# Two attention layers, causal pooling and gated feed-forward on one core

A Trainium2 kernel in raw Bass, and a series of changes to it. Each change is traced through the code, then its result is given.

The kernel keeps the activations `X` in SBUF and runs two attention layers, a pooling stage and a gated feed-forward, each in two column halves of 512. Every engine has a Python-side queue; `do` appends one piece of work that raises the engine's semaphore by one, and the token it returns is what later work waits on. Weights stream by DMA into three `WR` slots and are split by the Scalar, Vector and GpSimd engines into high and low parts in six `WS` slots, which `products` multiplies into PSUM banks with three matmuls per tile. Each `Norm` gathers squares in `PY`, sums them through bank 7 and has `spread` write the row factors into a PSUM bank for the Vector engine to read. Generators interleave this work, and `free`, `bank_free`, `spl_free` and `toks` hold the tokens of the last accesses to each buffer.

## The inputs

The reference program's inputs, by name, type and shape:

~~~text
x: float32 [1, 1024, 1024]
mem: float32 [1, 256, 1024]
norm_gain: float32 [2, 1024]
mem_norm_gain: float32 [1024]
w_in_even: float32 [1, 1024, 3584]
w_out_even: float32 [1, 1536, 1024]
q_norm_a: float32 [1, 64]
k_norm_a: float32 [1, 64]
sink_b: float32 [1, 8]
rel_bias: float32 [32, 8]
w_in_odd: float32 [1, 1024, 5120]
w_out_odd: float32 [1, 1536, 1024]
rpb_c: float32 [1, 16, 15, 31]
w_mem_kv: float32 [2, 1024, 1024]
final_norm_gain: float32 [1024]
norm_mix_g_2: float32 [1, 1024]
norm_ffn_g_2: float32 [1, 1024]
pool_w_2: float32 [1, 4, 256, 256]
pool_b_2: float32 [1, 1024]
pool_scale_2: float32 [1, 1024]
s5_lam_re_2: float32 [0, 64, 64]
s5_lam_im_2: float32 [0, 64, 64]
s5_log_dt_2: float32 [0, 64]
s5_b_re_2: float32 [0, 64, 64, 16]
s5_b_im_2: float32 [0, 64, 64, 16]
s5_c_re_2: float32 [0, 64, 16, 64]
s5_c_im_2: float32 [0, 64, 16, 64]
s5_d_2: float32 [0, 1024]
s5_w_out_2: float32 [0, 1024, 2048]
s5_b_out_2: float32 [0, 2048]
lru_w_in_2: float32 [0, 1024, 2048]
lru_conv_w_2: float32 [0, 4, 1024]
lru_conv_b_2: float32 [0, 1024]
lru_w_a_2: float32 [0, 4, 256, 256]
lru_b_a_2: float32 [0, 1024]
lru_w_x_2: float32 [0, 4, 256, 256]
lru_b_x_2: float32 [0, 1024]
lru_lam_2: float32 [0, 1024]
lru_w_out_2: float32 [0, 1024, 1024]
sb_w_qkv_2: float32 [0, 1024, 3072]
sb_q_g_2: float32 [0, 64]
sb_k_g_2: float32 [0, 64]
sb_w_o_2: float32 [0, 1024, 1024]
ffn_w_in_2: float32 [1, 1024, 5632]
ffn_conv_w_2: float32 [1, 3, 5632]
ffn_conv_b_2: float32 [1, 5632]
ffn_w_out_2: float32 [1, 2816, 1024]
~~~

## The kernel

This version passes the check below. Parts that the changes do not touch are left out, as marked.

~~~python
import math
from contextlib import ExitStack
import numpy as np
import concourse.bass as bass
from concourse import mybir
F = mybir.dt.float32
R = mybir.dt.float32r
ALU = mybir.AluOpType
ACT = mybir.ActivationFunctionType
AX = mybir.AxisListType
S = 1024
DM = 1024
MEM = 256
EPS = 1e-6
NEG = -1e30
HID = 2816
HT_TILES = HID // 128
RPITCH = 64
C_G0, C_G1, C_MEMG, C_FING, C_MIXG, C_FFNG, C_POOLB, C_POOLS = (8 * i for i in range(8))
C_CB = 64
C_CW = C_CB + 2 * HT_TILES
NCOL = C_CW + 3 * 2 * HT_TILES
class Engine:
    def __init__(self, name, sem):
        self.name, self.sem, self.count, self.queue, self.seen = name, sem, 0, [], {}
    def wait(self, *tokens):
        for t in tokens:
# ... lines 28 to 33 left out
            if self.seen.get(id(sem), 0) < value:
                self.seen[id(sem)] = value
                self.queue.append(lambda e, s=sem, v=value: e.wait_ge(s, v))
    def do(self, fn, *tokens):
        self.wait(*tokens)
        self.count += 1
        self.queue.append(lambda e, f=fn, s=self.sem: f(e).then_inc(s, 1))
        return (self.sem, self.count)
    def run(self, e):
        for f in self.queue:
            f(e)
class Chunk:
    def __init__(self, heads, wide, q_slot, slots, qk, maxima, exps, plan, turn, values, finish, release, after):
        self.heads, self.wide, self.q_slot, self.slots = heads, wide, q_slot, slots
        self.qk, self.maxima, self.exps, self.plan, self.turn = qk, maxima, exps, plan, turn
# ... lines 49 to 55 left out
    def __init__(self, sem):
        self.sem, self.count = sem, 0
def dma(eng, dsem, out, in_, *tokens):
    eng.wait(*tokens)
    dsem.count += 16
    eng.queue.append(lambda e: e.dma_start(out, in_).then_inc(dsem.sem, 16))
    return (dsem.sem, dsem.count)
def build(nc, d):
    ctx = ExitStack()
    with ctx:
        def sb(name, shape, dt=F):
            return ctx.enter_context(nc.sbuf_tensor(name, shape, dt))
        def sem(name):
            return ctx.enter_context(nc.semaphore(name))
        HT = sb("HT", [128, 2, 8, S], R)
        X = sb("X", [128, 8, S])
        YB = sb("YB", [128, 256])
        NRAW, NSPL = 3, 6
        WR = sb("WR", [128, NRAW, 512])
        WS = sb("WS", [128, NSPL, 2, 256], R)
        QKV = sb("QKV", [128, 16384], R)
        PY = sb("PY", [128, 3584])
        P = PY[:, 0:2048].rearrange("p (a n) -> p a n", a=2)
        YS = PY[:, 2048:3584].rearrange("p (a n) -> p a n", a=3)
        PT = sb("PT", [128, 2, 2, 512], R)
        F1 = sb("F1", [128, 512])
        SG = sb("SG", [128, S])
        EO = sb("EO", [128, 3072])
        ID = sb("ID", [128, 128])
        ON = sb("ON", [128, 1])
        MH = sb("MH", [128, 1])
        COL = sb("COL", [128, NCOL])
        CM = sb("CM", [128, 64])
        ST = sb("ST", [128, 8, 4])
        RD = sb("RD", [128, 2, 2, 2])
        SK = sb("SK", [128, 8])
        PCT = sb("PCT", [128, 4, 16])
        RB = sb("RB", [33, 8])
        SS = sb("SS", [128, 16])
        SM = sb("SM", [128, 16])
        PSB = sb("PSB", [128, 8])
        PS = ctx.enter_context(nc.psum_tensor("PS", [128, 8, 512], F))
        B_S, B_PT, B_O, B_X = 2, 4, 6, 7
        GQ = EO[:, 2944:3072].rearrange("p (a f) -> p a f", a=2)
# ... lines 100 to 108 left out
        def f32(ap):
            return ap.bitcast(F)
        PE, ACTE, DVE, POOL, SP = (Engine(n, sem("s_" + n)) for n in ("pe", "act", "dve", "pool", "sp"))
# ... lines 112 to 118 left out
        d_vec, d_bias, d_tab, d_out, d_mkv = (DmaSem(sem(n)) for n in ("d_vec", "d_bias", "d_tab", "d_out", "d_mkv"))
        def last(engine):
            return (engine.sem, engine.count)
        MX = EO[:, 0:2048].rearrange("p (c n) -> p c n", c=8)
# ... lines 123 to 140 left out
        raw_tok, spl_tok, raw_reads = {}, {}, {}
        def add_units(us):
            first, tiles = len(subs), []
            for pieces, kn, n in us:
                per = 256 // n if n <= 256 else 1
                for k in range(0, kn, per):
                    m = min(per, kn - k)
                    subs.append((len(units), k * n, m * n, k + m == kn))
                    tiles.append(m)
                units.append(pieces)
            return first, tiles
# ... lines 152 to 155 left out
        def split_sub(i):
# ... lines 157 to 160 left out
            slot, w = u % NRAW, i % NSPL
            hi = ACTE.do(lambda e: e.activation(WS[:, w, 0, 0:n], WR[:, slot, o:o + n], ACT.Copy),
                         raw_tok[u], spl_free[w])
            lo = (DVE if i < state["both"] and i % 3 else POOL).do(lambda e: e.tensor_tensor(WS[:, w, 1, 0:n], WR[:, slot, o:o + n],
                                                   f32(WS[:, w, 0, 0:n]), ALU.subtract),
                         hi, raw_tok[u], spl_free[w])
            spl_tok[i] = [hi, lo]
            raw_reads.setdefault(u, []).extend([hi, lo])
            if end:
                raw_free[slot] = raw_reads[u]
        def ahead(i):
            while state["split"] < min(i + NSPL - 1, len(subs)):
                split_sub(state["split"])
                state["split"] += 1
        def w_cols(src, k0, kn, cols):
            n = sum(c[1] for c in cols)
            def pieces(slot):
                v = WR[:, slot, 0:kn * n].rearrange("p (k n) -> p k n", n=n)
                at, out = 0, []
                for c, m in cols:
                    out.append((v[:, :, at:at + m],
                                src[128 * k0:128 * (k0 + kn), c:c + m].rearrange("(k p) n -> p k n", p=128)))
                    at += m
                return out
            return pieces, kn, n
        def w_rows(src, tiles, c0):
            def pieces(slot):
                out = []
                for k, runs in enumerate(tiles):
                    at = 0
                    for r, m in runs:
                        out.append((WR[at:at + m, slot, 128 * k:128 * k + 128], src[r:r + m, c0:c0 + 128]))
                        at += m
                return out
            return pieces, len(tiles), 128
        def products(first, tiles, final, out, rhs, rtok, out_free):
            k0, t, total = 0, None, sum(tiles)
            for j, m in enumerate(tiles):
                if final:
                    ahead(first + j)
                elif j == 0:
                    ahead(first)
                w = (first + j) % NSPL
                sides = [rhs(k0 + k) for k in range(m)]
                def mms(e, k0=k0, w=w, sides=sides):
                    for k, (rh, rl) in enumerate(sides):
                        wh, wl = WS[:, w, 0, 128 * k:128 * k + 128], WS[:, w, 1, 128 * k:128 * k + 128]
                        e.matmul(out, wh, rh, start=k0 + k == 0, stop=False)
                        e.matmul(out, wh, rl, start=False, stop=False)
                        x = e.matmul(out, wl, rh, start=False, stop=k0 + k == total - 1)
                    return x
                t = PE.do(mms, spl_tok[first + j], out_free if j == 0 else None, [rtok(k0 + k) for k in range(m)])
                if final:
                    spl_free[w] = [t]
                k0 += m
                if j < len(tiles) - 1:
                    yield
            return t
        class Norm:
            def __init__(self, src, n, stat, base, bank, second=None):
                self.src, self.n, self.stat, self.bank, self.second = src, n, stat, bank, second
                self.key = f"ACC{base}"
                self.acc = [PY[:, base:base + n], PY[:, 1024 + base:1024 + base + n]]
                self.prev = [None, None]
                self.token = None
            def feed(self, c, t_in):
                n = self.n
                for j in range(1 if self.second is None else 2):
                    acc, scale = self.acc[j], 1.0 if j == 0 else COL[:, self.second + c:self.second + c + 1]
                    if c == 0:
                        self.prev[j] = ACTE.do(lambda e, acc=acc, scale=scale: e.activation(acc, self.src(c), ACT.Square, scale=scale),
                                               t_in, t_c, free.get(self.key))
                        continue
                    i = counter["ys"] % 3
                    counter["ys"] += 1
                    T = YS[:, i, 0:n]
                    sq = ACTE.do(lambda e, T=T, scale=scale: e.activation(T, self.src(c), ACT.Square, scale=scale), t_in, t_c, free.get(f"YS{i}"))
                    self.prev[j] = DVE.do(lambda e, T=T, acc=acc: e.tensor_tensor(acc, acc, T, ALU.add), sq, self.prev[j])
                    free[f"YS{i}"] = [self.prev[j]]
            def close(self):
                nt, stat = self.n // 128, self.stat
                both = self.second is not None
                def sums(e):
                    for j in range(2 if both else 1):
                        for t in range(nt):
                            m = e.matmul(PS[:, B_X, 4 * j + t:4 * j + t + 1], self.acc[j][:, 128 * t:128 * t + 128], ON[:, :],
                                         start=True, stop=True)
                    return m
                mm = PE.do(sums, self.prev, t_on, bank_free[B_X])
                free[self.key] = [mm]
                half = MH[:, 0:1].to_broadcast([128, nt])
                v = DVE.do(lambda e: e.tensor_scalar(stat[:, 0:nt], PS[:, B_X, 0:nt], 1.0 / DM, EPS, ALU.mult, ALU.add), mm, free.get("STAT"))
                r = POOL.do(lambda e: e.tensor_tensor(stat[:, 4:4 + nt], stat[:, 0:nt], half, ALU.pow), v, t_mh)
                if both:
                    v = DVE.do(lambda e: e.scalar_tensor_tensor(out=stat[:, 8:12], in0=PS[:, B_X, 4:8], scalar=1.0 / DM, in1=stat[:, 4:8],
                                                                op0=ALU.mult, op1=ALU.mult), r)
                    v2 = DVE.do(lambda e: e.tensor_tensor(stat[:, 8:12], stat[:, 8:12], stat[:, 4:8], ALU.mult), v)
                    v2 = DVE.do(lambda e: e.tensor_scalar(stat[:, 8:12], stat[:, 8:12], EPS, None, ALU.add), v2)
                    r = POOL.do(lambda e: e.tensor_tensor(stat[:, 12:16], stat[:, 8:12], half, ALU.pow), v2, t_mh)
                    r = DVE.do(lambda e: e.tensor_tensor(stat[:, 12:16], stat[:, 12:16], stat[:, 4:8], ALU.mult), r)
                bank_free[B_X] = [v]
                yield
                yield
                banks = [(self.bank, 4)] + ([(self.bank + 2, 12)] if both else [])
                def spread(e):
                    for b, o in banks:
                        for t in range(nt):
                            m = e.matmul(PS[:, b, 128 * t:128 * t + 128], stat[:, o + t:o + t + 1].to_broadcast([128, 128]),
                                         ID[:, :], start=True, stop=True)
                    return m
                self.token = PE.do(spread, r, t_c, [bank_free[b] for b, _ in banks])
                free["STAT"] = [self.token]
        def norm_split(norm, col, dst, t_dst, t_in, ring, row):
            n = norm.n
            for c in range(8):
                k, T = ring[c % len(ring)]
                T = T[:, 0:n]
                t = DVE.do(lambda e, c=c, T=T: e.scalar_tensor_tensor(
                    out=T, in0=norm.src(c), scalar=COL[:, col + c:col + c + 1], in1=PS[:, norm.bank, 0:n],
                    op0=ALU.mult, op1=ALU.mult), norm.token, free.get(k), t_c, t_in[c])
                hi = ACTE.do(lambda e, c=c, T=T: e.activation(dst(0, c), T, ACT.Copy), t, t_dst)
                lo_on = (POOL, DVE)[c % 2]
                lo = lo_on.do(lambda e, c=c, T=T: e.tensor_tensor(dst(1, c), T, f32(dst(0, c)), ALU.subtract), hi, t_dst)
                free[k] = [hi, lo]
                row.append([hi, lo])
                yield
            bank_free[norm.bank] = [t]
        def half_of(n):
            return lambda c: X[:, c, 512 * n:512 * n + 512]
        def ht_half(n):
            return lambda part, c: HT[:, part, c, 512 * n:512 * n + 512]
        tasks, done, deferred = [], {}, []
        cursor = {"task": 0, "gen": None, "at": 0}
        def step_deferred():
            for g in list(deferred):
                if next(g, "end") == "end":
                    deferred.remove(g)
        def pump():
            if cursor["gen"] is None:
                if cursor["task"] >= len(tasks):
                    if deferred:
                        step_deferred()
                        return True
                    return False
                cursor["gen"], cursor["at"] = tasks[cursor["task"]][1](), 0
            cursor["at"] += 1
            if next(cursor["gen"], "end") == "end":
                done[tasks[cursor["task"]][0]] = True
                cursor["task"] += 1
                cursor["gen"], cursor["at"] = None, 0
            step_deferred()
            return True
# ... lines 313 to 317 left out
        def run_dense():
            while pump():
                pass
        def run_upto(n):
            while cursor["task"] < n:
                pump()
            while deferred:
                step_deferred()
        def proj(name, us, evac, rhs, rtok, width=S, apart=False, only=None):
            first, tiles = add_units(us)
            w = min(width, 512)
            nh = width // w
            def half(n):
                bank = counter["bank"] % 2
                counter["bank"] += 1
                t = yield from products(first, tiles, n == nh - 1 or only is not None, PS[:, bank, 0:w],
                                        lambda k: rhs(k, n * w, n * w + w), lambda k: rtok(n, k), bank_free[bank])
                toks["rhs_done"] = [t]
                g = evac(n, PS[:, bank, 0:w], t, bank)
                if g is not None:
                    next(g, None)
                    deferred.append(g)
            def gen():
                for n in range(nh):
                    yield from half(n)
                    if n < nh - 1:
                        yield
            if apart:
                for n in range(nh):
                    tasks.append((f"{name}:{n}", lambda n=n: half(n), len(tiles)))
            elif only is not None:
                tasks.append((name, lambda: half(only), len(tiles)))
            else:
                tasks.append((name, gen, nh * len(tiles)))
        def hi_of(hi, src, scale, t, *waits):
            return ACTE.do(lambda e: e.activation(hi, src, ACT.Copy, scale=scale), t, *waits)
        def lo_of(lo, src, hi, scale, t, *waits):
            if scale == 1.0:
# ... lines 356 to 361 left out
        HALF = (slice(0, 64), slice(64, 128))
# ... lines 363 to 418 left out
        def evac_gate(key):
# ... lines 420 to 428 left out
            return evac
        def evac_x(oc):
            def evac(n, ps, t, bank):
                sl = slice(512 * n, 512 * n + 512)
                x = DVE.do(lambda e: e.tensor_tensor(X[:, oc, sl], X[:, oc, sl], ps, ALU.add), t, toks["x"][oc])
                bank_free[bank] = [x]
                toks["x"][oc] = [x]
            return evac
        COS = EO[:, 0:512].rearrange("p (t f) -> p t f", t=8)
        SIN = EO[:, 512:1024].rearrange("p (t f) -> p t f", t=8)
        def evac_rope(key, gi, put):
            def evac(n, ps, t, bank):
# ... lines 441 to 444 left out
                A, B = EO[:, 1024:1536], EO[:, 1536:2048]
# ... lines 446 to 482 left out
        def attention(chunk, gate_key, q_slot, kv_slot, heads, keys, wants, slots, bias=None, sink=None, mem=False, wide=False, after=None):
# ... lines 484 to 534 left out
            def exps(t, h, pp, got):
# ... lines 536 to 553 left out
                return ex, recip, sl
            def plan(pp):
                span = [range(keys(t)[0], keys(t)[0] + keys(t)[1] // 128) for t in (2 * pp, 2 * pp + 1)]
                both = [k for k in span[0] if k in span[1]]
# ... lines 558 to 657 left out
        def drain():
            job = pend["job"]
            pend["job"] = None
            if job is None:
                return
            for i in range(len(job.banks)):
                if i >= 2:
                    job.t_o = job.a.values(job.h, job.banks[i - 2], *job.got[i - 2][:2], i == 2, False)
                turn_job(job, i)
            yield
            if finish_job(job, max(len(job.banks) - 2, 0)):
                yield
                job.a.finish(job.pp, job.t_o, job.a.recips[job.pp])
        def stream(a):
# ... lines 672 to 710 left out
            free[f"Q{a.q_slot}"] = [last(PE)]
        def gate_held():
            name, _, pieces = tasks[cursor["task"]]
            return name[-2:] in (":0", ":1") and gate_busy[int(name[-1])] and cursor["at"] >= pieces - 1
        def interleave(att, upto, steps):
            owed, left = 0.0, steps
            for _ in att:
                if cursor["task"] < upto or deferred:
                    todo = sum(t[2] for t in tasks[cursor["task"]:upto]) - (cursor["at"] if cursor["task"] < upto else 0)
                    owed += max(todo, 1) / max(left, 1)
                    while owed >= 1:
                        if cursor["task"] < upto and gate_held():
                            break
                        if cursor["task"] < upto:
                            pump()
                        else:
                            step_deferred()
                        owed -= 1
                left -= 1
        def rtok(n, k):
            return toks["rhs"][n][k]
        def in_units(w, cols):
            return [w_cols(w, 0, 4, cols), w_cols(w, 4, 4, cols)]
        def pairs_of(base, j):
            return [(base + 64 * j, 64), (base + 64 * (4 + j), 64)]
        def chunk_loop(layer, order, q_task, rows, w_in, gate0, w_out, att_of, steps_of, env):
            last_rows = [rows(i) for i in range(12)]
            def gate_task(i):
                g = f"g{layer}{i}"
                proj(g, in_units(w_in, [(gate0 + c, m) for c, m in rows(i)]), evac_gate(g), ht_rhs, rtok, apart=True)
            q_task(0)
            gate_task(0)
            first_tasks = len(tasks) - 1
            yield
            pend["slots"] = None
            free["PALL"] = [free["ACC0"], free["ACC512"], t_vec]
            before = env["before"]
            if before:
                run_upto(first_tasks - 2)
                while next(before, "end") != "end":
                    pump()
            run_upto(first_tasks)
            for i in range(12):
                att = stream(att_of(i, f"g{layer}{i}"))
                if i < 11:
                    q_task(i + 1)
                    gate_task(i + 1)
                    upto = len(tasks) - 1
                else:
                    reload_tasks(layer)
                    for oc in range(8):
                        us = [w_rows(w_out, [last_rows[4 * q + k] for k in range(4)], 128 * oc) for q in range(2)]
                        proj(f"o{layer}{oc}", us, evac_x(oc), ht_rhs, lambda n, k: toks["yp"][k][n])
                    upto = len(tasks)
                interleave(att, upto, steps_of(i))
                if i < 11:
                    run_upto(upto)
            for _ in drain():
                pump()
            free["ACC0"] = free["ACC512"] = [last(PE)]
            rr = []
            for n in range(2):
                sl = slice(512 * n, 512 * n + 512)
                hi = ACTE.do(lambda e, sl=sl: e.activation(y_dst(11, 0)[:, sl], SG[:, sl], ACT.Copy), toks["y11"], free["KV1"])
                lo = DVE.do(lambda e, sl=sl: e.tensor_tensor(y_dst(11, 1)[:, sl], SG[:, sl], f32(y_dst(11, 0)[:, sl]), ALU.subtract),
                            hi, free["KV1"])
                free[f"SG{n}"] = [hi, lo]
                rr.append([hi, lo])
            toks["yp"][11] = rr
            run_dense()
            free["HT"] = [last(PE)]
            base = len(tasks)
            for n in (0, 1):
                for oc in range(8):
                    us = [w_rows(w_out, [last_rows[8 + k] for k in range(4)], 128 * oc)]
                    proj(f"p{layer}{oc}{n}", us, evac_x(oc), lambda k, a, b: (y_dst(8 + k, 0)[:, a:b], y_dst(8 + k, 1)[:, a:b]),
                         lambda n, k: toks["yp"][8 + k][n], only=n)
            next(env["then"])
            norms, beside = env["norms"], env["beside"]
            for i in range(16):
                run_upto(base + i + 1)
                norms[i // 8].feed(i % 8, toks["x"][i % 8])
                if i >= 8:
                    next(beside, None)
        def y_dst(c, part):
            if c < 8:
                return HT[:, part, c, :]
            o = 1024 * part + (0 if c == 8 else 4096 + 6144 + 2048 * (c - 9))
            return QKV[:, o:o + 1024]
        def reload_tasks(layer):
            toks["yp"] = {}
            def gen():
                ring = 0
                t_ht = last(PE)
                for c in range(11):
                    toks["yp"][c] = [None, None]
                for k, (n, c) in enumerate([(n, c) for n in (0, 1) for c in range(8)] + [(n, c) for c in range(8, 11) for n in (0, 1)]):
                    wait = t_ht if c < 8 else (free["Q0"] if c == 8 else free["KV1"])
                    sl = slice(512 * n, 512 * n + 512)
                    i = ring % 3
                    ring += 1
                    flush_late()
                    ld = dma(SP, d_ys[i], YS[:, i, :], d["yd"][c, :, sl], toks[f"yd{c}{n}"], free.get(f"YS{i}"))
                    hi = ACTE.do(lambda e, i=i, c=c, sl=sl: e.activation(y_dst(c, 0)[:, sl], YS[:, i, :], ACT.Copy), ld, wait)
                    lo = (POOL, DVE)[k % 2].do(lambda e, i=i, c=c, sl=sl: e.tensor_tensor(y_dst(c, 1)[:, sl], YS[:, i, :], f32(y_dst(c, 0)[:, sl]),
                                                                                          ALU.subtract), hi, ld, wait)
                    free[f"YS{i}"] = [hi, lo]
                    toks["yp"][c][n] = [hi, lo]
                    if k % 2 == 1:
                        yield
            tasks.append((f"reload{layer}", gen, 12))
        s8, sm = 0.125, 128 ** -0.5
        def even_layer(env):
            w = d["w_in_even"]
            order = [("m", j) for j in range(4)] + [("a", j) for j in range(4)] + [("b", j) for j in range(4)]
            def q_task(i):
                kind, j = order[i]
                key, slot = f"q0{i}", i % 2
                if kind == "m":
                    proj(key, in_units(w, [(1536 + 128 * j, 128)]), evac_qm(key, slot, sm), ht_rhs, rtok)
                elif kind == "a":
                    if j == 0:
                        proj("ka", in_units(w, [(512, 128)]), evac_rope("ka", 1, lambda ps, a, b, t: put_k(ps, 1, a, b, t, free.get("KV1"))),
                             ht_rhs, rtok)
                        proj("va", in_units(w, [(640, 128)]), evac_v("va", 1), ht_rhs, rtok)
                    proj(key, in_units(w, pairs_of(0, j)), evac_rope(key, 0, lambda ps, a, b, t: put_q(ps, slot, a, b, s8, t, free.get(f"Q{slot}"))),
                         ht_rhs, rtok)
                else:
                    if j == 0:
                        proj("kb", in_units(w, [(1280, 128)]), evac_k("kb", 0), ht_rhs, rtok)
                        proj("vb", in_units(w, [(1408, 128)]), evac_v("vb", 0), ht_rhs, rtok)
                    proj(key, in_units(w, pairs_of(768, j)), evac_q(key, slot, s8), ht_rhs, rtok)
            def rows(i):
                kind, j = order[(i + 0)]
# ... lines 845 to 921 left out
        def mem_dst(part, c):
            return QKV[:, 2048 * part + 256 * c:2048 * part + 256 * c + 256]
        toks["x"] = [[t] for t in t_x]
        def ht(part, c):
            return HT[:, part, c, :]
        def ht_rhs(k, a, b):
            return HT[:, 0, k, a:b], HT[:, 1, k, a:b]
        def mem_rhs(k, a, b):
            return mem_dst(0, k)[:, a:b], mem_dst(1, k)[:, a:b]
        def xs(c):
            return X[:, c, :]
        def mem_head(chunk):
            return chunk
# ... lines 935 to 944 left out
        for layer in (0, 1):
            w = d["w_mem"][layer]
            for h in range(4):
                def ek(n, ps, t, bank, h=h, layer=layer):
                    rr = hi_lo(ps, k_at(layer, 0, 0, 256 * h, 256 * h + 256), k_at(layer, 0, 1, 256 * h, 256 * h + 256), 1.0, t)
                    bank_free[bank] = rr
# ... lines 951 to 953 left out
            for h in range(4):
                def ev(n, ps, t, bank, h=h, layer=layer):
                    c = ACTE.do(lambda e: e.activation(F1[:, 0:256], ps, ACT.Copy), t, free.get("F1"))
                    bank_free[bank] = [c]
# ... lines 958 to 971 left out
        HRING = [(f"NT{i}", EO[:, 512 * i:512 * i + 512]) for i in range(4)]
# ... lines 973 to 1003 left out
        dma(SP, d_tab, COS, d["cos"], free["EO"])
        dma(SP, d_tab, GQ[:, 0, :], bass.AP(d["qn"].tensor, 0, [[0, 128], [1, 64]]), free["EO"])
        dma(SP, d_tab, GQ[:, 1, :], bass.AP(d["kn"].tensor, 0, [[0, 128], [1, 64]]), free["EO"])
        t_tab = dma(SP, d_tab, SIN, d["sin"], free["EO"])
        free["RA"] = free["RB"] = free["EO"]
        def window_bias():
            ob = EO[0:33, 2048:2560]
            t1 = dma(SP, d_vec, ob, d["onehot"], free["EO"])
            for h in range(8):
                k = f"VB{h % 2}"
                vb = YS[:, h % 2, :]
                mm = PE.do(lambda e, h=h: e.matmul(PS[:, h % 2, :], RB[:, h:h + 1].to_broadcast([33, 128]), ob, start=True, stop=True),
                           t1, t_c, bank_free[h % 2])
                cp = DVE.do(lambda e, h=h, vb=vb: e.tensor_copy(vb, PS[:, h % 2, :]), mm, free.get(k))
# ... lines 1018 to 1022 left out
            return [free["VB0"], free["VB1"]]
        t_vec = window_bias()
        l1 = [Norm(half_of(n), 512, SS, 512 * n, B_S + n) for n in (0, 1)]
        l1_rows = [[], []]
        def l1_first():
            yield from l1[0].close()
            yield
            for i in range(4):
                free[f"NT{i}"] = [free["BIAS"], free["RA"], free["RB"], free["EO"]]
            g = norm_split(l1[0], C_G1, ht_half(0), free["HT"], toks["x"], HRING, l1_rows[0])
            while next(g, "end") != "end":
                if next(g, "end") != "end":
                    yield
        def l1_second():
            yield
            yield from l1[1].close()
            yield
            for _ in norm_split(l1[1], C_G1, ht_half(1), free["HT"], toks["x"], HRING, l1_rows[1]):
                pass
        env0.update(norms=l1, beside=l1_first(), then=odd)
        for _ in even:
            pass
        for _ in env0["beside"]:
            pass
        free["Q0"] = free["Q1"] = free["KV0"] = free["KV1"] = [last(PE)]
        for i, (a, b) in enumerate(((0, 2048), (4096, 6144))):
            t_mkv = dma(SP, d_mkv, QKV[:, 4096 + a:4096 + b].bitcast(F), d["mkv"][:, 2048 * i:2048 * i + 2048], mkv[-1], free["KV0"])
        toks["mkv1"] = [t_mkv]
        toks["rhs"] = l1_rows
        free["EO"] = [free["BIAS"], free["RA"], free["RB"], [last(ACTE), last(DVE), last(POOL)]]
        def eo_free():
            free["EO"] = [free[f"NT{i}"] for i in range(4)]
# ... lines 1055 to 1058 left out
        GFM = ST[:, :, :].rearrange("p a b -> p (a b)")[:, 0:8]
        HIST = YB[:, 0:128].rearrange("p (c n) -> p c n", c=8)
        PW = 528
        sets = [[EO[:, PW * i:PW * i + PW] for i in range(3)], [EO[:, PW * 3:PW * 4], EO[:, PW * 4:PW * 5], SG[:, 0:PW]]]
        set_free = [None, None]
        p_rows = [[None] * 8, [None] * 8]
        smalls = {}
        def pool_pair(n, g):
            b = B_S + n
            sl = slice(512 * n, 512 * n + 512)
            r1, r12 = PS[:, b, :], PS[:, b + 2, :]
            hs = {}
            for k in (1, 0):
                c, H, A, B = 2 * g + k, *sets[k]
                h = DVE.do(lambda e, c=c, H=H: e.scalar_tensor_tensor(out=H[:, 16:PW], in0=X[:, c, sl], scalar=GFM[:, c:c + 1], in1=r12,
                                                                      op0=ALU.mult, op1=ALU.mult),
                           fin[n].token, smalls["gfm"], toks["x"][c], set_free[k])
                if n == 0:
                    p = DVE.do(lambda e, H=H: e.memset(H[:, 0:16], 0.0))
                    DVE.do(lambda e, c=c, H=H: e.tensor_copy(HIST[:, c, :], H[:, 512:528]), h, free["YB"])
                else:
                    p = DVE.do(lambda e, c=c, H=H: e.tensor_copy(H[:, 0:16], HIST[:, c, :]), set_free[k])
                hs[k] = [h, p]
            sums = {}
            for k in (1, 0):
                c, H, A, B = 2 * g + k, *sets[k]
                E_ = (DVE, POOL)[k]
                src, t, a = H, hs[k], 0
                for q in range(g + 1):
                    s = 1 << q
                    a += s
                    dst = (A, B)[q % 2]
                    t = E_.do(lambda e, dst=dst, src=src, s=s, a=a: e.tensor_tensor(dst[:, a:PW], src[:, a:PW], src[:, a - s:PW - s], ALU.add),
                              t, set_free[k])
                    src = dst
                sums[k] = (src, t)
            for k in (0, 1):
                c, H, A, B = 2 * g + k, *sets[k]
                src, t = sums[k]
                if k == 1:
                    for c2 in (2 * g, 2 * g + 1):
                        x = DVE.do(lambda e, c2=c2: e.scalar_tensor_tensor(out=X[:, c2, sl], in0=X[:, c2, sl], scalar=COL[:, C_FING + c2:C_FING + c2 + 1],
                                                                           in1=r1, op0=ALU.mult, op1=ALU.mult), hs[0], hs[1])
                        smalls[f"x{n}{c2}"] = [ACTE.do(lambda e, c2=c2: e.activation(X[:, c2, sl], X[:, c2, sl], ACT.Identity, bias=PSB[:, c2:c2 + 1]),
                                                       x, smalls["psb"])]
                if n == 0:
                    t = DVE.do(lambda e, src=src, g=g: e.tensor_tensor(src[:, 16:32], src[:, 16:32], PCT[:, g, :], ALU.mult), t, t_c)
                t = DVE.do(lambda e, src=src, g=g, H=H: e.scalar_tensor_tensor(out=src[:, 16:PW], in0=src[:, 16:PW], scalar=1.0 / (2 << g),
                                                                               in1=H[:, 16:PW], op0=ALU.mult, op1=ALU.subtract), t)
                hi = ACTE.do(lambda e, src=src, c=c: e.activation(HT[:, 0, c, sl], src[:, 16:PW], ACT.Copy), t, free["HT"])
                lo = POOL.do(lambda e, src=src, c=c: e.tensor_tensor(HT[:, 1, c, sl], src[:, 16:PW], f32(HT[:, 0, c, sl]), ALU.subtract),
                             hi, free["HT"])
                set_free[k] = [hi, lo]
                p_rows[n][c] = [hi, lo]
            bank_free[b] = bank_free[b + 2] = [x]
        def fin_first():
            yield from fin[0].close()
            yield
            smalls["psb"] = DVE.do(lambda e: e.tensor_tensor(PSB[:, :], COL[:, C_POOLB:C_POOLB + 8], COL[:, C_POOLS:C_POOLS + 8], ALU.mult), t_c)
            smalls["gfm"] = DVE.do(lambda e: e.tensor_tensor(GFM, COL[:, C_FING:C_FING + 8], COL[:, C_MIXG:C_MIXG + 8], ALU.mult), t_c,
                                   [last(ACTE)])
            set_free[0] = [free["EO"], free["BIAS"]]
            set_free[1] = [free["EO"], free["BIAS"], free["SG0"], free["SG1"]]
            for g in range(4):
                pool_pair(0, g)
                yield
        groups = [(0, 8), (8, 15), (15, 22)]
        pool_first, plan = [], []
        def last_weights():
            for n in (0, 1):
                pool_first.append(add_units([w_cols(d["pool_w"][g], 0, 2, [(0, 256)]) for g in range(4)])[0])
            for g0, g1 in groups:
                for j in range(g0, g1):
                    for base in (0, HID):
                        c0 = [(base + 128 * j, 128)]
                        plan.append(("in", j, base, g0, g1, *add_units(in_units(d["ffn_in"], c0))))
                for oc in range(8):
                    c0 = [(128 * oc, 128)]
                    us = [w_cols(d["ffn_out"], g0, 4, c0), w_cols(d["ffn_out"], g0 + 4, g1 - g0 - 4, c0)]
                    plan.append(("out", oc, 0, g0, g1, *add_units(us)))
            yield
        beside = fin_first()
        env1.update(norms=fin, beside=beside, before=l1_rest(), then=last_weights())
        for _ in odd:
            pass
        ffn = [Norm(half_of(n), 512, SM, 512 * n, B_S + n) for n in (0, 1)]
        def pool_products(n, g):
            u = pool_first[n] + 2 * g
            ahead(u)
            sl = slice(512 * n, 512 * n + 512)
            for o in range(2):
                c = 2 * g + o
                bank = counter["bank"] % 2
                counter["bank"] += 1
                def mms(e, o=o, bank=bank):
                    out = PS[:, bank, :]
                    for k in range(2):
                        rh, rl = HT[:, 0, 2 * g + k, sl], HT[:, 1, 2 * g + k, sl]
                        wh, wl = (WS[:, (u + k) % NSPL, x, 128 * o:128 * o + 128] for x in (0, 1))
                        e.matmul(out, wh, rh, start=k == 0, stop=False)
                        e.matmul(out, wh, rl, start=False, stop=False)
                        m = e.matmul(out, wl, rh, start=False, stop=k == 1)
                    return m
                t = PE.do(mms, spl_tok[u], spl_tok[u + 1], p_rows[n][2 * g], p_rows[n][2 * g + 1], bank_free[bank])
                x = DVE.do(lambda e, c=c, bank=bank: e.scalar_tensor_tensor(out=X[:, c, sl], in0=PS[:, bank, :], scalar=COL[:, C_POOLS + c:C_POOLS + c + 1],
                                                                            in1=X[:, c, sl], op0=ALU.mult, op1=ALU.add), t, smalls[f"x{n}{c}"])
                bank_free[bank] = [x]
                smalls[f"x{n}{c}"] = [x]
                ffn[n].feed(c, x)
            spl_free[u % NSPL] = spl_free[(u + 1) % NSPL] = [t]
            return t
        second = fin[1].close()
        next(second)
        for _ in beside:
            pass
        pool_products(0, 0)
        pool_products(0, 1)
        for _ in second:
            pass
        for g in range(4):
            pool_pair(1, g)
            if g < 2:
                pool_products(0, 2 + g)
        ffn_rows = [[], []]
        HR2 = [(f"N2{i}", EO[:, 512 * i:512 * i + 512]) for i in range(4)]
        first_half = ffn[0].close()
        next(first_half)
        pool_products(1, 0)
        for _ in first_half:
            pass
        pool_products(1, 1)
        pool_products(1, 2)
        t_pool = pool_products(1, 3)
        for i in range(4):
            free[f"N2{i}"] = set_free
        for _ in norm_split(ffn[0], C_FFNG, ht_half(0), [t_pool], [smalls[f"x0{c}"] for c in range(8)], HR2, ffn_rows[0]):
            pass
        for c in range(8):
            toks["x"][c] = smalls[f"x1{c}"]
        def ffn_second():
            yield from ffn[1].close()
            for _ in norm_split(ffn[1], C_FFNG, ht_half(1), [t_pool], toks["x"], HR2, ffn_rows[1]):
                pass
        htok = ffn_rows
        rest = ffn_second()
        ut = QKV[:, :].rearrange("p (j x n) -> p j x n", j=8, x=2)
        utok = {}
        ufree = [free["Q0"], free["Q1"], free["KV0"], free["KV1"]]
        bufs = [PY[:, 1024:2048], PY[:, 2560:3584], SG[:, :], EO[:, 2048:3072]]
        buf_free = [[free["ACC512"], t_pool], [free["YS1"], free["YS2"]], set_free, set_free]
        val = None
        for i, (kind, j, base, g0, g1, first, tiles) in enumerate(plan):
            b0 = 2 * (i % 4)
            ps = PS[:, b0:b0 + 2, :].rearrange("p b n -> p (b n)")
            def u_rhs(k, a, b):
                return ut[:, k, 0, a:b], ut[:, k, 1, a:b]
            for n in range(2):
                a, b = 512 * n, 512 * n + 512
                if kind == "in":
                    p = products(first, tiles, n == 1, PS[:, b0 + n, :], lambda k: ht_rhs(k, a, b), lambda k: htok[n][k], bank_free[b0 + n])
                else:
                    p = products(first, tiles, n == 1, PS[:, b0 + n, :], lambda k: u_rhs(k, a, b), lambda k: utok[k], bank_free[b0 + n])
                try:
                    while True:
                        next(p)
                except StopIteration as end:
                    t = end.value
                while i == 0 and n == 0 and next(rest, "end") != "end":
                    pass
            if kind == "in":
                col = j + (HT_TILES if base else 0)
                bi = i % 4
                T = bufs[bi]
                w = [COL[:, C_CW + k * 2 * HT_TILES + col:C_CW + k * 2 * HT_TILES + col + 1] for k in range(3)]
                c2 = ACTE.do(lambda e, T=T, ps=ps, w=w, col=col: e.activation(T, ps, ACT.Identity, bias=COL[:, C_CB + col:C_CB + col + 1],
                                                                              scale=w[2]), t, buf_free[bi])
# ... lines 1235 to 1261 left out
        def _(e):
            SP.run(e)
        @block.scalar
        def _(e):
            ACTE.run(e)
        @block.vector
        def _(e):
            DVE.run(e)
        @block.gpsimd
        def _(e):
            POOL.run(e)
# ... lines 1273 to 1275 left out
def shape_constants():
# ... lines 1277 to 1294 left out
    cmask = np.tile(np.where(ok, f(0), f(NEG)), (2, 1)).astype(f)
# ... lines 1296 to 1298 left out
def kernel(**inputs):
# ... lines 1300 to 1318 left out
    for name, v in arrays.items():
        v = np.ascontiguousarray(v)
        feed[f"in_{name}"] = v
        d[name] = nc.dram_tensor(f"in_{name}", v.shape, mybir.dt.from_np(v.dtype), kind="ExternalInput").ap()
    d["out"] = nc.dram_tensor("outT", (DM, S), F, kind="ExternalOutput").ap()
    d["yd"] = nc.dram_tensor("yd", (12, 128, S), F, kind="Internal").ap()
    d["mkv"] = nc.dram_tensor("mkv", (128, 4096), F, kind="Internal").ap()
    d["bvec"] = nc.dram_tensor("bvec", (8, 65536), F, kind="Internal").ap()
# ... lines 1327 to 1330 left out
~~~

## The check

Each version is built for the chip and then run in the instruction-level simulator with its race detector on. The run must end, and the outputs must be finite and agree with the reference within bounds. A version can fail by a data race (a PSUM bank conflict among them), a semaphore race, a deadlock, NaN or inf, wrong values, a read of memory that it has not written, or a refusal by the build. The simulator fills memory that was never written with NaN and refuses most reads of bytes that still belong to an earlier tile.

## Change 1, to the kernel above

~~~diff
--- before.py
+++ after.py
@@ -1122,6 +1122,7 @@
             for g in range(4):
                 pool_pair(0, g)
                 yield
+                yield
         groups = [(0, 8), (8, 15), (15, 22)]
         pool_first, plan = [], []
         def last_weights():
~~~

The change adds a second `yield` after each `pool_pair(0, g)` in `fin_first`, so the pairs are spread over more steps of `beside`. Two things are to be checked: whether every `pool_pair(0, g)` has set its `p_rows` and `smalls` entries before `pool_products(0, g)` uses them, and whether the steps left after `next(second)` share `STAT`, `PS` banks and `X` safely with `fin[1].close()`.

`fin_first` yields three times before its first pair: twice inside `close()` and once after it. In `chunk_loop`, `next(beside, None)` runs for `i` from 8 to 15, which is eight calls. The fourth queues pair 0, the sixth pair 1 and the eighth pair 2; the fifth and seventh stop at the added `yield`. Pair 3 is left to `for _ in beside:`, which stands before `pool_products(0, 0)`. All eight entries of `p_rows[0]` and of `smalls[f"x{n}{c2}"]` for `n` 0 are therefore set when the products read them.

Only pair 3 now follows `next(second)`. That call queues `sums` into bank 7 (`B_X`) and the `stat` arithmetic, whose first `v` waits on `free["STAT"]`, set by the spread of `fin[0]` in the third call. Pair 3 touches neither: it reads banks 2 and 4, works in `EO` and `SG`, and rewrites `X[:, 6:8, 0:512]`. The later spread fills banks 3 and 5, which `pool_pair(1, g)` reads. A token exists only after its producer is queued, so the new queue order closes no circle of waits.

Verdict: it passes the check.

Result: the version passed the check.

## Change 2, to the kernel above

~~~diff
--- before.py
+++ after.py
@@ -1184,8 +1184,7 @@
         first_half = ffn[0].close()
         next(first_half)
         pool_products(1, 0)
-        for _ in first_half:
-            pass
+        next(first_half, None)
         pool_products(1, 1)
         pool_products(1, 2)
         t_pool = pool_products(1, 3)
@@ -1201,6 +1200,17 @@
                 pass
         htok = ffn_rows
         rest = ffn_second()
+        groups = [(0, 8), (8, 15), (15, 22)]
+        plan = []
+        for g0, g1 in groups:
+            for j in range(g0, g1):
+                for base in (0, HID):
+                    c0 = [(base + 128 * j, 128)]
+                    plan.append(("in", j, base, g0, g1, *add_units(in_units(d["ffn_in"], c0))))
+            for oc in range(8):
+                c0 = [(128 * oc, 128)]
+                us = [w_cols(d["ffn_out"], g0, 4, c0), w_cols(d["ffn_out"], g0 + 4, g1 - g0 - 4, c0)]
+                plan.append(("out", oc, 0, g0, g1, *add_units(us)))
         ut = QKV[:, :].rearrange("p (j x n) -> p j x n", j=8, x=2)
         utok = {}
         ufree = [free["Q0"], free["Q1"], free["KV0"], free["KV1"]]
~~~

The change replaces the loop that exhausts `first_half` with one `next(first_half, None)`, and rebuilds `groups` and `plan` after `rest`, calling `add_units` again for the `ffn_in` and `ffn_out` weights. Two things are to be checked: whether `spread` for `ffn[0]` is queued before `norm_split` reads `PS[:, norm.bank]`, and whether each `WS` slot `split_sub` refills is ordered after its earlier accesses through `spl_free`.

`close()` holds two bare `yield` lines, and `self.token = PE.do(spread, ...)` stands after both. `next(first_half)` stops at the first, `next(first_half, None)` at the second, and nothing advances `first_half` again. The bank of `ffn[0]` is `B_S + 0`, bank 2. `norm_split(ffn[0], ...)` still reads `PS[:, norm.bank, 0:n]`, with `norm.token` left at `None`. Bank 2 still holds the `r1` that `pool_pair(0, g)` read, because `pool_products` uses banks 0 and 1 only and the second half uses 3 and 5.

The rebuilt `plan` points at new subs, so `ahead` first splits the subs of the old entries into the same six slots. No matmul reads those. `spl_free[w]` still names the last PE token that read the slot, and both `hi` and `lo` wait on it, so no product loses weights it is still reading.

What decides is the absent spread. Tokens 0 to 511 enter the feed-forward scaled by the factor of the state before pooling, not by that of the `X` just accumulated, and the output for that half is wrong.

Verdict: it gives wrong values.

Result: the version gave wrong values.

~~~text
output 0 (1, 1024, 1024): relative error 6.812e-01 (under 2e-2 is asked for); farthest at (0, 3, 19): -1.7739139795303345 for 88.53975677490234
~~~

## Change 3, to the kernel above

~~~diff
--- before.py
+++ after.py
@@ -1173,8 +1173,7 @@
             pass
         pool_products(0, 0)
         pool_products(0, 1)
-        for _ in second:
-            pass
+        next(second, None)
         for g in range(4):
             pool_pair(1, g)
             if g < 2:
@@ -1184,8 +1183,7 @@
         first_half = ffn[0].close()
         next(first_half)
         pool_products(1, 0)
-        for _ in first_half:
-            pass
+        next(first_half, None)
         pool_products(1, 1)
         pool_products(1, 2)
         t_pool = pool_products(1, 3)
@@ -1201,6 +1199,17 @@
                 pass
         htok = ffn_rows
         rest = ffn_second()
+        groups = [(0, 8), (8, 15), (15, 22)]
+        plan = []
+        for g0, g1 in groups:
+            for j in range(g0, g1):
+                for base in (0, HID):
+                    c0 = [(base + 128 * j, 128)]
+                    plan.append(("in", j, base, g0, g1, *add_units(in_units(d["ffn_in"], c0))))
+            for oc in range(8):
+                c0 = [(128 * oc, 128)]
+                us = [w_cols(d["ffn_out"], g0, 4, c0), w_cols(d["ffn_out"], g0 + 4, g1 - g0 - 4, c0)]
+                plan.append(("out", oc, 0, g0, g1, *add_units(us)))
         ut = QKV[:, :].rearrange("p (j x n) -> p j x n", j=8, x=2)
         utok = {}
         ufree = [free["Q0"], free["Q1"], free["KV0"], free["KV1"]]
~~~

The change replaces the loops exhausting `second` and `first_half` with single `next` calls, and rebuilds `groups` and `plan` after `rest` with fresh `add_units` calls. Two things are to be checked: whether `spread` for `fin[1]` and `ffn[0]` is queued before `pool_pair` and `norm_split` read its banks, and whether each `WS` slot `split_sub` refills is ordered after its earlier accesses through `spl_free`.

In `close()` the call `PE.do(spread, ...)` comes after two `yield` lines. `next(second)` reaches the first and `next(second, None)` the second; no later line advances `second`. Banks 3 and 5, which `pool_pair(1, g)` names as `r1` and `r12`, are never filled with the factors of `fin[1]`, and `fin[1].token` is still `None`, so `h` waits on no matmul for them. The Vector engine multiplies `X[:, c, 512:1024]` by whatever earlier work left in those banks, first into `H` and then into `X` itself.

`first_half` has the same fault: its spread into bank 2 is not queued, and `norm_split(ffn[0], ...)` reads the older `r1` there. That call stands after all four `pool_pair(1, g)`, so the second half of `X` is spoiled first.

For the rebuilt `plan`, `ahead` splits the old subs into the six `WS` slots before the new ones. Matmuls read none of them, and `spl_free[w]` still names the slot's last PE reader, which `hi` and `lo` await. So no product loses weights it is still reading; the values from token 512 on are wrong.

Verdict: it gives wrong values.

Result: the version gave wrong values.

~~~text
output 0 (1, 1024, 1024): relative error 3.710e+01 (under 2e-2 is asked for); farthest at (0, 807, 668): -10944.23828125 for 30.95923614501953
~~~

## Change 4, to the kernel above

~~~diff
--- before.py
+++ after.py
@@ -1173,8 +1173,7 @@
             pass
         pool_products(0, 0)
         pool_products(0, 1)
-        for _ in second:
-            pass
+        next(second, None)
         for g in range(4):
             pool_pair(1, g)
             if g < 2:
~~~

The change replaces the loop that exhausts `second`, the generator from `fin[1].close()`, with one `next(second, None)` before the `pool_pair(1, g)` calls. Two things are to be checked: whether `spread` for `fin[1]` is queued and `fin[1].token` set before `pool_pair(1, g)` reads `r1` and `r12`, and whether `free["STAT"]` and `bank_free` order `ffn[0].close()` after the last accesses to what it rewrites.

`second` is `fin[1].close()`, whose body has two bare `yield` lines before `self.token = PE.do(spread, ...)`. `next(second)` stops at the first, `next(second, None)` resumes and stops at the second, and the generator is not touched again. For `n` 1, `pool_pair` takes `r1` from bank `B_S + 1` = 3 and `r12` from bank 5. Neither receives the factors, and `fin[1].token`, `None` since `__init__`, adds no wait. So `H[:, 16:PW]` and then `X[:, c2, sl]`, columns 512 to 1023, are multiplied by values that earlier work left there.

For `ffn[0].close()`, `free["STAT"]` still names the spread of `fin[0]`. `ffn[0]` has its `stat` in `SM`, whose last matmul reader stands before that spread in the Tensor engine's queue. `bank_free[B_X] = [v]` covers the last read of bank 7, and `bank_free[2]` holds the `x` of `pool_pair(0, 3)`. That reuse is ordered.

The missing spread alone decides: the residual and the pooled input of tokens 512 to 1023 carry arbitrary factors into the output.

Verdict: it gives wrong values.

Result: the version gave wrong values.

~~~text
output 0 (1, 1024, 1024): relative error 3.709e+01 (under 2e-2 is asked for); farthest at (0, 807, 668): -10944.23828125 for 30.95923614501953
~~~
